# A change to a kernel

A Trainium2 kernel in Tile for eight cores. Each change is traced through the code before it is run; then its result is given, and at the end why.

## The reference

~~~python
import jax, jax.numpy as jnp
from jax import lax
import numpy as np
D_MODEL = 1024
BATCH = 1
SEQ = 1024
DEPTH = 1
CHUNK = 64
D_MIX = D_MODEL
D_HGRN = D_MIX // 2
D_CONV = D_MIX - D_HGRN
HGRN_HEAD_DIM = 128
HGRN_HEADS = D_HGRN // HGRN_HEAD_DIM
CONV_WIDTH = 3
CONV_GROUPS = 8
EPS = 1e-6
IN_COLS = 4 * D_HGRN + 4 * D_CONV
kernel_name = "hgrn2_shortconv_parallel_hybrid"
def rmsnorm(x, g):
    xf = x.astype(jnp.float32)
    y = xf * lax.rsqrt(jnp.mean(xf * xf, axis=-1, keepdims=True) + EPS)
    return (y * g.astype(jnp.float32)).astype(x.dtype)
def grouped_rmsnorm(x, g, n_groups):
    bsz, s, w = x.shape
    xf = x.astype(jnp.float32).reshape(bsz, s, n_groups, w // n_groups)
    y = xf * lax.rsqrt(jnp.mean(xf * xf, axis=-1, keepdims=True) + EPS)
    return (y.reshape(bsz, s, w) * g.astype(jnp.float32)).astype(x.dtype)
def hgrn2_chunkwise(q, log_f, k, v):
    bsz, s, h, dk = q.shape
    dv = v.shape[-1]
    nc = s // CHUNK
    def split(t):
        return t.reshape(bsz, nc, CHUNK, h, t.shape[-1]).transpose(0, 3, 1, 2, 4)
    q, log_f, k, v = (split(t).astype(jnp.float32) for t in (q, log_f, k, v))
    b = jnp.cumsum(log_f, axis=3)
    g = b[..., -1:, :]
    q_dec = q * jnp.exp(b)
    k_inv = k * jnp.exp(-b)
    k_end = k * jnp.exp(g - b)
    causal = jnp.tril(jnp.ones((CHUNK, CHUNK), dtype=bool))
    scores = jnp.einsum('bhnck,bhnsk->bhncs', q_dec, k_inv)
    scores = jnp.where(causal, scores, 0.0)
    o_intra = jnp.einsum('bhncs,bhnsv->bhncv', scores, v)
    chunk_update = jnp.einsum('bhnsk,bhnsv->bhnkv', k_end, v)
    chunk_decay = jnp.exp(g[..., 0, :])
    def step(state, inp):
        dec, upd = inp
        return dec[..., None] * state + upd, state
    s0 = jnp.zeros((bsz, h, dk, dv), jnp.float32)
    _, s_before = lax.scan(step, s0, (jnp.moveaxis(chunk_decay, 2, 0),
                                      jnp.moveaxis(chunk_update, 2, 0)))
    s_before = jnp.moveaxis(s_before, 0, 2)
    o_inter = jnp.einsum('bhnck,bhnkv->bhncv', q_dec, s_before)
    o = o_intra + o_inter
    return o.transpose(0, 2, 3, 1, 4).reshape(bsz, s, h, dv)
def causal_depthwise_conv(u, w):
    c = u.shape[-1]
    return lax.conv_general_dilated(
        u, w.astype(u.dtype)[:, None, :], window_strides=(1,),
        padding=[(CONV_WIDTH - 1, 0)],
        dimension_numbers=('NWC', 'WIO', 'NWC'), feature_group_count=c)
def setup_float32(seed: int = 0) -> dict:
    key = jax.random.key(0)
    ks = jax.random.split(key, 9)
    f32 = jnp.float32
    x = jax.random.normal(ks[0], (BATCH, SEQ, D_MODEL), f32)
    norm_gain = 1.0 + 0.02 * jax.random.normal(ks[1], (DEPTH, D_MODEL), f32)
    w_in = jax.random.normal(ks[2], (DEPTH, D_MODEL, IN_COLS), f32) * D_MODEL ** -0.5
    lb_logits = 1.0 + 0.1 * jax.random.normal(ks[3], (DEPTH + 1, D_HGRN), f32)
    conv_w = jax.random.normal(ks[4], (DEPTH, CONV_WIDTH, D_CONV), f32) * CONV_WIDTH ** -0.5
    hgrn_norm_gain = 1.0 + 0.02 * jax.random.normal(ks[5], (DEPTH, D_HGRN), f32)
    conv_norm_gain = 1.0 + 0.02 * jax.random.normal(ks[6], (DEPTH, D_CONV), f32)
    w_out = jax.random.normal(ks[7], (DEPTH, D_MIX, D_MODEL), f32) * D_MIX ** -0.5
    final_norm_gain = 1.0 + 0.02 * jax.random.normal(ks[8], (D_MODEL,), f32)
    return {"x": x, "norm_gain": norm_gain, "w_in": w_in, "lb_logits": lb_logits,
            "conv_w": conv_w, "hgrn_norm_gain": hgrn_norm_gain,
            "conv_norm_gain": conv_norm_gain, "w_out": w_out,
            "final_norm_gain": final_norm_gain}
def reference_float32(x, norm_gain, w_in, lb_logits, conv_w, hgrn_norm_gain,
              conv_norm_gain, w_out, final_norm_gain):
    bsz, s, _ = x.shape
    lower_bounds = jnp.cumsum(jax.nn.softmax(lb_logits.astype(jnp.float32), axis=0), axis=0)
    splits = [D_HGRN, 2 * D_HGRN, 3 * D_HGRN, 4 * D_HGRN,
              4 * D_HGRN + D_CONV, 4 * D_HGRN + 2 * D_CONV, 4 * D_HGRN + 3 * D_CONV]
    for l in range(DEPTH):
        h = rmsnorm(x, norm_gain[l])
        proj = jnp.einsum('bsd,dc->bsc', h, w_in[l])
        q, f_logit, i_in, z_a, u, gate_b, gate_c, z_b = jnp.split(proj, splits, axis=-1)
        lb = lower_bounds[l]
        f = lb + (1.0 - lb) * jax.nn.sigmoid(f_logit.astype(jnp.float32))
        log_f = jnp.log(f)
        k = 1.0 - f
        hs = (bsz, s, HGRN_HEADS, HGRN_HEAD_DIM)
        o_a = hgrn2_chunkwise(q.reshape(hs), log_f.reshape(hs), k.reshape(hs), i_in.reshape(hs))
        o_a = grouped_rmsnorm(o_a.reshape(bsz, s, D_HGRN).astype(x.dtype),
                              hgrn_norm_gain[l], HGRN_HEADS)
        o_a = o_a * jax.nn.silu(z_a)
        y_b = gate_b * causal_depthwise_conv(gate_c * u, conv_w[l])
        o_b = grouped_rmsnorm(y_b, conv_norm_gain[l], CONV_GROUPS) * jax.nn.silu(z_b)
        mixed = jnp.concatenate([o_a, o_b], axis=-1)
        x = x + jnp.einsum('bsc,cd->bsd', mixed, w_out[l])
    return rmsnorm(x, final_norm_gain)
_drawn_inputs = setup_float32
def setup_float32(seed=0):
    import zlib
    import numpy as np
    out = dict(_drawn_inputs(seed))
    spreads = {}
    factors = {}
    for name, (base, spread) in spreads.items():
        noise = np.random.default_rng([zlib.crc32(name.encode()), seed]).standard_normal(out[name].shape)
        drawn = base * np.exp(spread * noise) if base else spread * noise
        out[name] = __import__('jax').numpy.asarray(drawn.astype(out[name].dtype))
    for name, factor in factors.items():
        out[name] = (out[name] * factor).astype(out[name].dtype)
    return out
def setup_inputs():
    return {k: jnp.asarray(v).astype(jnp.bfloat16) for k, v in setup_float32(0).items()}
def reference(**inputs):
    out = reference_float32(**{k: v.astype(jnp.float32) for k, v in inputs.items()})
    return jax.tree.map(lambda v: v.astype(jnp.bfloat16), out)
~~~

## The kernel

This version passes the check below.

~~~python
import ml_dtypes
import numpy as np
import concourse.bass as bass
import concourse.tile as tile
from concourse import mybir
from concourse.kernels.custom_comms.operand import DstId, remote_transfer
from concourse.libnrt import (
    TRN2_NUM_CORES_PER_NODE,
    PhysicalAddress,
    get_dma_mask_from_physical,
    logical_to_physical_core_id,
)
NODE = TRN2_NUM_CORES_PER_NODE
FP = mybir.dt.float32
BF = mybir.dt.bfloat16
ACT = mybir.ActivationFunctionType
ALU = mybir.AluOpType
P = 128
T = 512
EPS = 1e-6
def input_shard_spec():
    pair = "hbm"
    return {
        "x": (None, ("core_a", "core_b"), None),
        "lb_logits": (None, pair),
        "conv_w": (None, None, pair),
        "hgrn_norm_gain": (None, pair),
        "conv_norm_gain": (None, pair),
    }
def _peer(node, lg, rank):
    src = logical_to_physical_core_id(lg, node, trn_type="TRN2")
    dst = logical_to_physical_core_id(lg - lg % 8 + rank, node, trn_type="TRN2")
    pa = PhysicalAddress.from_phys(dst)
    return DstId(rid=pa.rid, pnc=pa.pnc), get_dma_mask_from_physical(src, dst)
def _pick(mask, taken, n):
    free = [e for e in range(16) if (mask & ~taken) >> e & 1][:n]
    assert len(free) == n
    return sum(1 << e for e in free)
def kernel(tc: tile.TileContext, ins: dict, outs: list) -> None:
    nc = tc.nc
    x = ins["x"][0]
    w_in = ins["w_in"][0]
    w_out = ins["w_out"][0]
    out = outs[0][0]
    eye = np.eye(P, dtype=np.float32)
    s = np.arange(P)
    tri = (s[:, None] % 64 <= s[None, :64]).astype(np.float32)
    blk = (s[:, None] // 64 == s[None, :] // 64).astype(np.float32) / 64.0
    ctab = nc.inline_tensor(np.concatenate([eye, tri, blk], axis=1).astype(ml_dtypes.bfloat16), name="ctab")
    with (
        tc.sbuf_pool(name="sb", bufs=1) as sb,
        tc.psum_pool(name="ps", bufs=8) as ps,
    ):
        def bank(shape, dt=FP, name="bank"):
            return ps.tile(shape, dt, name=name, tag="bank")
        E = mybir.EngineType
        ms = tc.manual_schedule(engines={E.Activation, E.PE, E.DVE, E.Pool})
        ms.__enter__()
        nc.scalar.preload_act_table_set("silu_and_others")
        flat = lambda ap: ap.rearrange("p a c -> p (a c)")
        xt = []
        h_t = nc.tensor.partition_id() % 2
        xt = [sb.tile([P, 1024], BF, name=f"x{m}") for m in range(2)]
        nc.sync.dma_start(out=xt[0][:], in_=x[0:P, :])
        rows_g = sb.tile([8, P], BF, name="rows_g")
        NR = 14
        rows = sb.tile([NR, P], BF, name="rows")
        cst = sb.tile([P, 320], BF, name="cst")
        warm = sb.tile([P, T], BF, name="warm")
        nc.vector.memset(warm[:], 0.0)
        nc.scalar.dma_start(out=cst[:], in_=ctab[:, :])
        nc.scalar.dma_start(out=rows_g[:], in_=ins["norm_gain"][0].rearrange("(r c) -> r c", c=P))
        nc.scalar.dma_start(out=xt[1][:], in_=x[P : 2 * P, :])
        nc.scalar.dma_start(out=rows[0:4, :], in_=ins["lb_logits"].rearrange("l (i c) -> (l i) c", c=P))
        nc.gpsimd.dma_start(out=rows[4:6, :], in_=ins["hgrn_norm_gain"].rearrange("l (i c) -> (l i) c", c=P))
        nc.gpsimd.dma_start(out=rows[6:8, :], in_=ins["conv_norm_gain"].rearrange("l (i c) -> (l i) c", c=P))
        nc.gpsimd.dma_start(out=rows[8:14, :], in_=ins["conv_w"][0].rearrange("j (i c) -> (j i) c", c=P))
        ident = cst[:, 0:128]
        tri2 = cst[:, 128:192]
        blkones = cst[:, 192:320]
        pid = nc.sync.partition_id()
        h_s = pid % 2
        col = dict(q=0, f=1, i=2, za=3, u=4, b=5, c=6, zb=7)
        w_v = w_in.rearrange("(k p) c -> p k c", p=P)
        W = {g: sb.tile([P, 8, 256], BF, name=f"w_{g}") for g in col}
        def load_w(g):
            nc.sync.dma_start(out=W[g][:], in_=w_v[:, :, bass.ds(h_s * 256 + col[g] * 512, 256)])
        for g in ("f", "i", "q", "u", "c", "b", "zb", "za"):
            load_w(g)
        wo = sb.tile([P, 8, 1024], BF, name="wo")
        def load_wo(which):
            for n in which:
                row = ((h_s * 2 + n % 4) % 4) * P + n // 4 * 512
                nc.sync.dma_start(out=wo[:, n, :], in_=w_out[bass.ds(row, P), :])
        PK = 264
        pk = sb.tile([P, PK], BF, name="pk")
        s_in = sb.tile([P, 3, PK], BF, name="s_in")
        mix_in = [sb.tile([P, 2, P], BF, name=f"mix_in{i}") for i in range(2)]
        rb = sb.tile([P, 8, 1024], BF, name="rb")
        coll = tc.collective(
            replica_groups=[list(range(8))],
            shared_outs=[s_in[:], mix_in[0][:], mix_in[1][:], rb[:]],
            sems=13,
        )
        cc = coll.__enter__()
        sem_s = cc.sems[0]
        sem_m = cc.sems[1:3]
        sem_o = [None] + list(cc.sems[3:10])
        sem_h = [None] + list(cc.sems[10:13])
        def arms():
            for arm in tc.SwitchCoreId([mybir.EngineType.Pool], n=4 * NODE):
                yield arm.node_id_4 & 1, arm.logical, arm.logical % 8
        zero = sb.tile([P, PK], BF, name="zero")
        nc.gpsimd.memset(zero[:], 0.0)
        nc.gpsimd.memset(pk[:], 0.0)
        ones = sb.tile([P, P], BF, name="ones")
        nc.vector.memset(ones[:], 1.0 / P)
        unit = sb.tile([P, P], BF, name="unit")
        nc.vector.memset(unit[:], 1.0)
        nhalf = sb.tile([P, 1], FP, name="nhalf")
        nc.gpsimd.memset(nhalf[:], -0.5)
        epst = sb.tile([P, 1], FP, name="epst")
        nc.vector.memset(epst[:], EPS)
        reset = sb.tile([P, 2, P], BF, name="reset")
        nc.vector.memset(reset[:], 1.0)
        nc.vector.memset(reset[:, :, 0:1], 0.0)
        sc = sb.tile([P, 4, P], BF, name="sc")
        nc.vector.memset(sc[:], 0.0)
        par_g = sb.tile([P, 8], FP, name="par_g")
        par = sb.tile([P, NR], FP, name="par")
        gain_a = lambda i: par[:, 4 + i : 5 + i]
        gain_b = lambda i: par[:, 6 + i : 7 + i]
        cw = lambda j, i: par[:, 8 + 2 * j + i : 9 + 2 * j + i]
        lbd = sb.tile([P, 5, 2], FP, name="lbd")
        fa = lambda i: lbd[:, 2, i : i + 1]
        fb = lambda i: lbd[:, 3, i : i + 1]
        nfb = lambda i: lbd[:, 4, i : i + 1]
        hT = sb.tile([P, 8, 256], BF, name="hT")
        ss = sb.tile([P, 4], FP, name="ss")
        rs = sb.tile([P, 2], FP, name="rs")
        diag = [sb.tile([P, P], BF, name=f"diag{m}") for m in range(2)]
        junk = [sb.tile([P, 1024], BF, name=f"junk{m}") for m in range(2)]
        wb = bank([P, T])
        for _ in range(3):
            nc.tensor.matmul(wb[:], warm[:, 0:P], warm[:], start=True, stop=True)
        def stat(m, cut):
            nc.scalar.activation(
                junk[m][:, 0:cut], xt[m][:, 0:cut], ACT.Square, scale=1.0 / 32, accum_out=ss[:, m : m + 1])
            if cut < 1024:
                nc.vector.scalar_tensor_tensor(
                    junk[m][:, cut:], xt[m][:, cut:], 1.0 / 1024, xt[m][:, cut:], ALU.mult, ALU.mult,
                    accum_out=ss[:, m + 2 : m + 3])
        def root(m, cut):
            c = ss[:, m : m + 1]
            if cut < 1024:
                nc.vector.tensor_scalar(c, c, ss[:, m + 2 : m + 3], EPS, ALU.add, ALU.add)
            else:
                nc.vector.tensor_scalar(c, c, EPS, None, ALU.add)
            nc.gpsimd.tensor_tensor(rs[:, m : m + 1], c, nhalf[:], ALU.pow)
        pp = bank([P, 32], BF)
        def trans(m):
            for k in range(8):
                nc.tensor.matmul(
                    tp[2 * m + k // 4][:, k % 4, :], xt[m][:, k * P : (k + 1) * P], ident, start=True, stop=True)
        def evac_dve(m, k, n):
            nc.vector.tensor_tensor(
                hT[:, k : k + n, m * P : (m + 1) * P], tp[2 * m + k // 4][:, k % 4 : k % 4 + n, :],
                par_g[:, k : k + n].unsqueeze(2).to_broadcast([P, n, P]), ALU.mult)
        def evac_act(m, k):
            nc.scalar.activation(
                hT[:, k, m * P : (m + 1) * P], tp[2 * m + k // 4][:, k % 4, :], ACT.Copy, scale=par_g[:, k : k + 1])
        th = sb.tile([P, T], FP, name="th")
        lf = sb.tile([P, T], FP, name="lf")
        kk = sb.tile([P, T], FP, name="kk")
        b = sb.tile([P, 4, P], FP, name="b")
        be = sb.tile([P, 4, P], FP, name="be")
        enb = sb.tile([P, T], FP, name="enb")
        eb = sb.tile([P, 4, P], FP, name="eb")
        kinv = sb.tile([P, T], BF, name="kinv")
        rsb = sb.tile([P, 256], BF, name="rsb")
        tp = [bank([P, 4, P]) for _ in range(4)]
        CUT = 640
        stat(0, CUT)
        nc.tensor.transpose(pp[:, 0:8], rows_g[:], cst[0:8, 0:8])
        trans(0)
        nc.vector.tensor_copy(par_g[:], pp[:, 0:8])
        root(0, CUT)
        evac_dve(0, 0, 4)
        stat(1, 1024)
        trans(1)
        evac_dve(0, 4, 4)
        evac_dve(1, 0, 4)
        root(1, 1024)
        for k in (6, 7):
            evac_act(1, k)
        evac_dve(1, 4, 2)
        nc.vector.tensor_scalar(diag[0][:], ident, rs[:, 0:1], None, ALU.mult)
        nc.vector.tensor_scalar(diag[1][:], ident, rs[:, 1:2], None, ALU.mult)
        nc.tensor.transpose(pp[:, 8 : 8 + NR], rows[:], cst[0:NR, 0:NR])
        nc.vector.tensor_copy(par[:], pp[:, 8 : 8 + NR])
        nc.vector.tensor_sub(lbd[:, 0, :], par[:, 0:2], par[:, 2:4])
        def raw(k):
            return hT[:, k, :]
        def full(k):
            return hn[:, k, :]
        def proj(acc, g, i, rhs, ks=range(8)):
            for k in ks:
                nc.tensor.matmul(acc, W[g][:, k, i * P : (i + 1) * P], rhs(k), start=(k == 0), stop=(k == 7))
        rs_ps = bank([P, 256])
        f_ps = [bank([P, 256]) for _ in range(2)]
        for k in (0, 1, 2, 3, 6, 4, 5, 7):
            nc.tensor.matmul(f_ps[0][:], W["f"][:, k, 0:P], raw(k), start=(k == 0), stop=(k == 7))
        for m in range(2):
            nc.tensor.matmul(rs_ps[:, m * P : (m + 1) * P], unit[:], diag[m][:], start=True, stop=True)
        proj(f_ps[1][:], "f", 1, raw)
        nc.scalar.copy(rsb[:], rs_ps[:])
        nc.scalar.activation(lbd[:, 1, :], lbd[:, 0, :], ACT.Tanh, scale=0.5)
        v_ps = bank([P, 2, 256])
        for m in range(2):
            for k in range(8):
                nc.tensor.matmul(v_ps[:, m, :], hT[:, k, m * P : (m + 1) * P], W["i"][:, k, :], start=(k == 0), stop=(k == 7))
        for i in range(2):
            sl = slice(i * 256, (i + 1) * 256)
            nc.vector.tensor_tensor(th[:, sl], f_ps[i][:], rsb[:], ALU.mult)
            nc.scalar.activation(th[:, sl], th[:, sl], ACT.Tanh, scale=0.5)
            if i == 0:
                nc.vector.tensor_scalar(lbd[:, 2, :], lbd[:, 1, :], 0.25, 0.75, ALU.mult, ALU.add)
                nc.vector.tensor_scalar(lbd[:, 3, :], lbd[:, 1, :], -0.25, 0.25, ALU.mult, ALU.add)
                nc.vector.tensor_scalar(lbd[:, 4, :], lbd[:, 1, :], 0.25, -0.25, ALU.mult, ALU.add)
        xr = sb.tile([P, 1024], BF, name="xr")
        fg = sb.tile([P, 1024], BF, name="fg")
        hn = sb.tile([P, 8, 256], BF, name="hn")
        rs2 = sb.tile([P, 256], BF, name="rs2")
        nc.gpsimd.tensor_tensor(rs2[:], rsb[:], rsb[:], ALU.mult)
        for k in range(8):
            nc.gpsimd.tensor_tensor(hn[:, k, :], hT[:, k, :], rsb[:], ALU.mult)
        over_heads = lambda row: row.unsqueeze(1).to_broadcast([P, 2, 256])
        heads = lambda ap: ap.rearrange("p (i t) -> p i t", i=2)
        nc.scalar.preload_act_table_set("natural_log_exp_and_others")
        halves = [(slice(i * 256, (i + 1) * 256), slice(2 * i, 2 * i + 2)) for i in range(2)]
        for i, (sl, s2) in enumerate(halves):
            nc.scalar.activation(lf[:, sl], th[:, sl], ACT.Ln, bias=fa(i), scale=fb(i))
            nc.vector.tensor_scalar(kk[:, sl], th[:, sl], nfb(i), fb(i), ALU.mult, ALU.add)
        dcw = sb.tile([P, 6, P], BF, name="dcw")
        for j in range(3):
            for i in range(2):
                nc.vector.tensor_scalar(dcw[:, 2 * j + i, :], ident, cw(j, i), None, ALU.mult)
        v = sb.tile([P, 2, 256], BF, name="v")
        def save_v(m):
            nc.scalar.activation(v[:, m, :], v_ps[:, m, :], ACT.Copy, scale=rs[:, m : m + 1])
        q_ps = bank([P, 2, 256])
        for i in range(2):
            proj(q_ps[:, i, :], "q", i, raw)
        for sl, s2 in halves:
            nc.vector.tensor_tensor_scan(flat(b[:, s2, :]), flat(reset[:]), lf[:, sl], 0.0, ALU.mult, ALU.add)
            nc.vector.tensor_tensor(be[:, s2, :], b[:, s2, :], b[:, s2, 63:64].to_broadcast([P, 2, P]), ALU.subtract)
        for i, (sl, s2) in enumerate(halves):
            save_v(i)
            nc.scalar.activation(enb[:, sl], flat(be[:, s2, :]), ACT.Exp, scale=-1.0)
            nc.vector.tensor_mul(kinv[:, sl], kk[:, sl], enb[:, sl])
        nc.scalar.activation(flat(eb[:]), flat(be[:]), ACT.Exp)
        e63 = sb.tile([P, 4], FP, name="e63")
        nc.scalar.activation(e63[:], b[:, :, 63], ACT.Exp)
        u_p = bank([P, 2, 256])
        for i in range(2):
            proj(u_p[:, i, :], "u", i, raw)
        c_p = bank([P, 2, 256])
        kT_ps = bank([P, 4, P], BF)
        for n in range(4):
            nc.tensor.transpose(kT_ps[:, n, :], kinv[:, n * P : (n + 1) * P], ident)
        proj(c_p[:, 0, :], "c", 0, raw, range(5))
        kT = sb.tile([P, 4, P], BF, name="kT")
        nc.scalar.copy(kT[:], kT_ps[:])
        us = sb.tile([P, 2, 256], BF, name="us")
        ebr = sb.tile([P, 2, 256], FP, name="ebr")
        nc.gpsimd.tensor_tensor(ebr[:], heads(flat(eb[:])), over_heads(rsb[:]), ALU.mult)
        G = sb.tile([P, 2], FP, name="G")
        nc.vector.tensor_mul(G[:], eb[:, 0::2, 127], e63[:, 1::2])
        nc.vector.tensor_tensor(us[:], u_p[:], over_heads(rs2[:]), ALU.mult)
        up = bank([P, 4, P])
        for n in range(4):
            nc.tensor.matmul(up[:, n, :], kT[:, n, :], v[:, n % 2, n // 2 * P : (n // 2 + 1) * P], start=True, stop=True)
        proj(c_p[:, 0, :], "c", 0, raw, range(5, 8))
        proj(c_p[:, 1, :], "c", 1, raw)
        t0 = sb.tile([P, 2, P], FP, name="t0")
        t1 = sb.tile([P, 2, P], FP, name="t1")
        X = sb.tile([P, 2, P], BF, name="X")
        nc.vector.tensor_copy(t0[:], up[:, 0::2, :])
        for i in range(2):
            nc.scalar.activation(X[:, i, :], t0[:, i, :], ACT.Copy, scale=G[:, i : i + 1])
            nc.vector.scalar_tensor_tensor(t1[:, i, :], t0[:, i, :], G[:, i : i + 1], up[:, 2 * i + 1, :], ALU.mult, ALU.add)
        pf = sb.tile([P, 4], FP, name="pf")
        nc.gpsimd.tensor_copy(pf[:, 0::2], e63[:, 0::2])
        nc.gpsimd.tensor_tensor(pf[:, 1::2], e63[:, 0::2], G[:], ALU.mult)
        nc.gpsimd.tensor_tensor(pk[:, 260:262], pf[:, 1::2], eb[:, 1::2, 127], ALU.mult)
        for i in range(2):
            nc.vector.tensor_scalar(pk[:, i * P : (i + 1) * P], t1[:, i, :], eb[:, 2 * i + 1, 127:128], None, ALU.mult)
        nc.vector.tensor_mul(pk[:, 256:260].rearrange("p (i c) -> p i c", i=2), c_p[:, :, 254:], us[:, :, 254:])
        qd = sb.tile([P, 4, P], BF, name="qd")
        nc.vector.tensor_mul(heads(flat(qd[:])), q_ps[:], ebr[:])
        for node, lg, r in arms():
            tr, taken = [], 0
            for d in (1, 2, 3):
                dst, mask = _peer(node, lg, (r + 2 * d) % 8)
                mk = _pick(mask, taken, 4)
                taken |= mk
                tr.append(remote_transfer(
                    dst_ids=[dst], dma_engine_mask=mk, remote_sem=sem_s.sem,
                    src=pk[:] if r + 2 * d < 8 else zero[:], dst=s_in[:, d - 1, :]))
            cc.remote_dma_fused(tr)
        nc.gpsimd.memset(xr[:, 0:1], 0.0)
        nc.sync.dma_start(out=xr[:], in_=x[bass.ds(h_s * P, P), :])
        load_wo([4, 5, 0, 1])
        nc.sync.dma_start(out=fg[:], in_=ins["final_norm_gain"][None, :].to_broadcast([P, 1024]))
        load_wo([6, 7, 2, 3])
        cc.wait_inc(sem_s, 12, acquire=[s_in[:]])
        b_p = bank([P, 2, 256])
        proj(b_p[:, 0, :], "b", 0, full)
        sd_ps = bank([P, 4, 64])
        sf_ps = bank([64, 4, 64])
        for n in range(4):
            lo, hi = kinv[:, n * P : n * P + 64], kinv[:, n * P + 64 : (n + 1) * P]
            nc.tensor.matmul(sd_ps[0:64, n, :], lo, qd[:, n, 0:64], start=True, stop=True)
            nc.tensor.matmul(sd_ps[64:128, n, :], hi, qd[:, n, 64:], start=True, stop=True)
            nc.tensor.matmul(sf_ps[:, n, :], lo, qd[:, n, 64:], start=True, stop=True)
        nc.scalar.copy(sc[0:64, :, 64:], sf_ps[:])
        qf = sb.tile([P, 4, P], BF, name="qf")
        nc.gpsimd.tensor_tensor(qf[:], qd[:], pf[:].unsqueeze(2).to_broadcast([P, 4, P]), ALU.mult)
        for lo in (0, 64):
            part = slice(lo, lo + 64)
            nc.vector.tensor_tensor(
                sc[part, :, part], sd_ps[part], tri2[part].unsqueeze(1).to_broadcast([64, 4, 64]), ALU.mult)
        cu = sb.tile([P, 2, 258], BF, name="cu")
        nc.vector.tensor_mul(cu[:, :, 2:], c_p[:], us[:])
        dd = sb.tile([P, 2, 2], FP, name="dd")
        nc.gpsimd.tensor_copy(dd[:, 0, :], s_in[:, 0, 260:262])
        nc.gpsimd.tensor_tensor(dd[:, 1, :], s_in[:, 0, 260:262], s_in[:, 1, 260:262], ALU.mult)
        nc.vector.tensor_copy(cu[:, :, 0:2], s_in[:, 0, 256:260].rearrange("p (i c) -> p i c", i=2))
        sums = [sb.tile([P, 2, P], BF, name=f"sums{j}") for j in range(2)]
        for j in range(2):
            for i in range(2):
                c = slice(i * P, (i + 1) * P)
                nc.vector.scalar_tensor_tensor(
                    sums[j][:, i, :], s_in[:, j + 1, c], dd[:, j, i : i + 1], sums[0][:, i, :] if j else s_in[:, 0, c],
                    ALU.mult, ALU.add)
        t_b = bank([P, 12])
        t_p = [t_b[:, 0:4].rearrange("p (a c) -> p a c", c=1), t_b[:, 4:12].rearrange("p (a c) -> p a c", c=2)]
        y_ps = bank([P, 2, 256])
        zb_p = [bank([P, 256]) for _ in range(2)]
        o_ps = bank([P, T])
        r_b = bank([P, 4, P])
        za_p = bank([P, 2, 256])
        r_p = [bank([P, 4, P]), r_b]
        proj(b_p[:, 1, :], "b", 1, full)
        bs = sb.tile([P, 2, 256], FP, name="bs")
        nc.scalar.copy(bs[:], b_p[:])
        for i in range(2):
            for j in range(3):
                nc.tensor.matmul(y_ps[:, i, :], dcw[:, 2 * j + i, :], cu[:, i, j : j + 256], start=(j == 0), stop=(j == 2))
        yb = sb.tile([P, T], BF, name="yb")
        nc.vector.tensor_mul(heads(yb[:]), y_ps[:], bs[:])
        sq_b = sb.tile([P, T], BF, name="sq_b")
        nc.vector.tensor_mul(sq_b[:], yb[:], yb[:])
        blkc = lambda n: slice(n * P, (n + 1) * P)
        for n in range(4):
            nc.tensor.matmul(
                o_ps[:, blkc(n)], v[:, n % 2, n // 2 * P : (n // 2 + 1) * P], sc[:, n, :], start=(n == 0), stop=False, skip_group_check=True)
        for i in range(2):
            nc.tensor.matmul(o_ps[:, blkc(2 * i + 1)], X[:, i, :], qd[:, 2 * i + 1, :], start=False, stop=False, skip_group_check=True)
        for i in range(2):
            nc.tensor.matmul(
                o_ps[:, i * 256 : (i + 1) * 256], sums[1][:, i, :], flat(qf[:, 2 * i : 2 * i + 2, :]),
                start=False, stop=(i == 1), skip_group_check=True)
        sq_a = sb.tile([P, T], BF, name="sq_a")
        nc.scalar.activation(sq_a[:], o_ps[:], ACT.Square)
        lt = [sb.tile([P, 4, g], FP, name=f"lt{g}") for g in (1, 2)]
        rt = sb.tile([P, 4, 2], BF, name="rt")
        rw = [sb.tile([P, 4, g, P // g], BF, name=f"rw{g}") for g in (1, 2)]
        og = sb.tile([P, T], FP, name="og")
        def means(ab):
            sq, col_ = ((sq_a, ones[:, 0:1]) if ab == 0 else (sq_b, blkones[:, 0:P:64]))
            for n in range(4):
                nc.tensor.matmul(t_p[ab][:, n, :], sq[:, blkc(n)], col_, start=True, stop=True)
        def spread(ab):
            for n in range(4):
                nc.tensor.matmul(
                    r_p[ab][:, n, :], flat(rw[ab][:, n]), ident, start=(n == 0), stop=(n == 3), skip_group_check=True)
        cols = [slice(0, 320), slice(320, 640), slice(640, 896), slice(896, 1024)]
        acc = [o_ps[:, 0:320], flat(r_p[0][:])[:, 0:320], y_ps[:, 1, :]]
        def residual(copy, n):
            copy(acc[n], xr[:, cols[n]])
        on = [sb.tile([P, T], BF, name=f"on{ab}") for ab in range(2)]
        def on1(i):
            c = halves[i][0]
            nc.vector.scalar_tensor_tensor(on[1][:, c], yb[:, c], gain_b(i), flat(r_p[1][:])[:, c], ALU.mult, ALU.mult)
        proj(zb_p[0][:], "zb", 0, full, range(4))
        means(1)
        proj(zb_p[0][:], "zb", 0, full, range(4, 8))
        means(0)
        nc.scalar.activation(lt[1][:], t_p[1], ACT.Ln, bias=epst[:])
        nc.scalar.activation(rt[:], lt[1][:], ACT.Exp, scale=-0.5)
        nc.scalar.activation(lt[0][:], t_p[0], ACT.Ln, bias=epst[:])
        nc.scalar.activation(rw[0][:, :, 0, :], lt[0][:].to_broadcast([P, 4, P]), ACT.Exp, scale=-0.5)
        nc.scalar.preload_act_table_set("silu_and_others")
        for i in range(2):
            nc.vector.tensor_scalar(og[:, i * 256 : (i + 1) * 256], o_ps[:, i * 256 : (i + 1) * 256], gain_a(i), None, ALU.mult)
        nc.vector.tensor_copy(rw[1][:], rt[:].unsqueeze(3).to_broadcast([P, 4, 2, 64]))
        residual(nc.vector.tensor_copy, 2)
        proj(zb_p[1][:], "zb", 1, full)
        spread(1)
        spread(0)
        on1(0)
        on1(1)
        residual(nc.vector.tensor_copy, 0)
        nc.vector.tensor_mul(on[0][:], og[:], flat(r_p[0][:]))
        for i in range(2):
            proj(za_p[:, i, :], "za", i, full)
        sz = [sb.tile([P, T], BF, name=f"sz{ab}") for ab in range(2)]
        mix = [sb.tile([P, T], BF, name=f"mix{ab}") for ab in range(2)]
        for ab in (1, 0):
            for i in range(2):
                sl = halves[i][0]
                nc.scalar.activation(sz[ab][:, sl], (za_p[:, i, :], zb_p[i][:])[ab], ACT.Silu)
                nc.vector.tensor_mul(mix[ab][:, sl], on[ab][:, sl], sz[ab][:, sl])
            if ab:
                residual(nc.vector.tensor_copy, 1)
        for node, lg, r in arms():
            dst, mask = _peer(node, lg, r ^ 1)
            for ab in (1, 0):
                tr, taken = [], 0
                for i in range(2):
                    mk = _pick(mask, taken, 8)
                    taken |= mk
                    c0 = i * 256 + (1 - r % 2) * P
                    tr.append(remote_transfer(
                        dst_ids=[dst], dma_engine_mask=mk, remote_sem=sem_m[ab].sem,
                        src=mix[ab][:, c0 : c0 + P], dst=mix_in[ab][:, i, :]))
                cc.remote_dma_fused(tr)
        nc.scalar.preload_act_table_set("natural_log_exp_and_others")
        pid_a = nc.scalar.partition_id()
        for ab in (1, 0):
            cc.wait_inc(sem_m[ab], 16, acquire=[mix_in[ab][:]])
        y = sb.tile([P, 1024], BF, name="y")
        yss = sb.tile([P, 9], FP, name="yss")
        yj = sb.tile([P, 1024], BF, name="yj")
        yo = sb.tile([P, 1024], BF, name="yo")
        acc.append(bank([P, 128])[:])
        nc.tensor.matmul(acc[3], ident, xr[:, cols[3]], start=True, stop=False, skip_group_check=True)
        def add_rows(lhsT, n):
            for a, c in zip(acc, cols):
                nc.tensor.matmul(a, lhsT, wo[:, n, c], start=False, stop=False, skip_group_check=True)
        for ab in (1, 0):
            for i in range(2):
                add_rows(mix[ab][:, bass.ds(h_t * P + i * 256, P)], 4 * ab + i)
        for i in range(2):
            add_rows(mix_in[1][:, i, :], 6 + i)
        for n, (a, c) in enumerate(zip(acc, cols)):
            for i in range(2):
                nc.tensor.matmul(a, mix_in[0][:, i, :], wo[:, 2 + i, c], start=False, stop=(i == 1), skip_group_check=True)
            nc.scalar.activation(yj[:, c], a, ACT.Square, scale=1.0 / 32, accum_out=yss[:, n : n + 1])
            nc.vector.tensor_tensor(y[:, c], a, fg[:, c], ALU.mult)
            if n < 3:
                nc.gpsimd.tensor_tensor(yss[:, 4 + n : 5 + n], yss[:, n : n + 1], yss[:, 3 + n : 4 + n] if n else epst[:], ALU.add)
        nc.scalar.activation(yss[:, 7:8], yss[:, 3:4], ACT.Ln, bias=yss[:, 6:7])
        nc.scalar.activation(yss[:, 8:9], yss[:, 7:8], ACT.Exp, scale=-0.5)
        lr = [slice(0, 512), slice(512, 1024)]
        for c in lr:
            nc.vector.tensor_scalar(yo[:, c], y[:, c], yss[:, 8:9], None, ALU.mult)
        ms.__exit__(None, None, None)
        via = {6: 3, 7: 5}
        back = {3: 6, 5: 7}
        for node, lg, r in arms():
            if r == 0:
                for k in (1, 2, 3):
                    for c, sem in zip(lr, (sem_h[k], sem_o[k])):
                        cc.wait_inc(sem, 16, acquire=[rb[:, k, c]])
                for k in range(4, 8):
                    cc.wait_inc(sem_o[k], 16 if k == 6 else 8, acquire=[rb[:, k, :]])
            else:
                def send(to, n, src, slot, sem):
                    dst, mask = _peer(node, lg, to)
                    cc.remote_dma_fused([remote_transfer(
                        dst_ids=[dst], dma_engine_mask=_pick(mask, 0, n), remote_sem=sem.sem, src=src, dst=slot)])
                if r < 4:
                    for c, sem in zip(lr, (sem_h[r], sem_o[r])):
                        send(0, 16, yo[:, c], rb[:, r, c], sem)
                else:
                    send(via.get(r, 0), 16 if r == 7 else 8, yo[:], rb[:, r, :], sem_o[r])
                if r in back:
                    k = back[r]
                    cc.wait_inc(sem_o[k], 8 if r == 3 else 16, acquire=[rb[:, k, :]])
                    send(0, 16 if r == 3 else 8, rb[:, k, :], rb[:, k, :], sem_o[k])
        coll.__exit__(None, None, None)
        def store(eng, idx, k, c, src):
            eng.dma_start(out=out[k * P : (k + 1) * P, c], in_=src, cond=(idx == 0))
        full_row = slice(0, 1024)
        sp, act = (nc.sync, pid), (nc.scalar, pid_a)
        store(*sp, 0, lr[0], yo[:, lr[0]])
        store(*act, 0, lr[1], yo[:, lr[1]])
        for q, k, n in ((sp, 1, 0), (act, 1, 1), (sp, 2, 0), (act, 3, 0), (sp, 4, 2), (act, 2, 1), (sp, 3, 1), (act, 5, 2), (sp, 6, 2), (act, 7, 2)):
            c = (lr + [full_row])[n]
            store(*q, k, c, rb[:, k, c])
~~~

## The check

Each version is built for the chip and then run in the instruction-level simulator with its race detector on. The run must end, and the outputs must be finite and agree with the reference within bounds. A version can fail by a data race, a semaphore race, a deadlock, NaN or inf, wrong values, a read of memory that it has not written, or a refusal by the build. The simulator fills memory that was never written with NaN and refuses most reads of bytes that still belong to an earlier tile. Tile gives a tile its slot at its first write; tiles of one tag take their slots in the order in which the code first writes them, while other ready work may be reordered; a deadlock over slots is found when the kernel is built.

## Change 1, to the kernel above

~~~diff
--- before.py
+++ after.py
@@ -292,7 +292,7 @@
         pf = sb.tile([P, 4], FP, name="pf")
         nc.gpsimd.tensor_copy(pf[:, 0::2], e63[:, 0::2])
         nc.gpsimd.tensor_tensor(pf[:, 1::2], e63[:, 0::2], G[:], ALU.mult)
-        nc.gpsimd.tensor_tensor(pk[:, 260:262], pf[:, 1::2], eb[:, 1::2, 127], ALU.mult)
+        nc.gpsimd.tensor_tensor(pk[:, 260:264].bitcast(FP), pf[:, 1::2], eb[:, 1::2, 127], ALU.mult)
         for i in range(2):
             nc.vector.tensor_scalar(pk[:, i * P : (i + 1) * P], t1[:, i, :], eb[:, 2 * i + 1, 127:128], None, ALU.mult)
         nc.vector.tensor_mul(pk[:, 256:260].rearrange("p (i c) -> p i c", i=2), c_p[:, :, 254:], us[:, :, 254:])
@@ -326,22 +326,20 @@
         nc.scalar.copy(sc[0:64, :, 64:], sf_ps[:])
         qf = sb.tile([P, 4, P], BF, name="qf")
         nc.gpsimd.tensor_tensor(qf[:], qd[:], pf[:].unsqueeze(2).to_broadcast([P, 4, P]), ALU.mult)
+        cu = sb.tile([P, 2, 258], BF, name="cu")
+        nc.vector.tensor_mul(cu[:, :, 2:], c_p[:], us[:])
         for lo in (0, 64):
             part = slice(lo, lo + 64)
             nc.vector.tensor_tensor(
                 sc[part, :, part], sd_ps[part], tri2[part].unsqueeze(1).to_broadcast([64, 4, 64]), ALU.mult)
-        cu = sb.tile([P, 2, 258], BF, name="cu")
-        nc.vector.tensor_mul(cu[:, :, 2:], c_p[:], us[:])
-        dd = sb.tile([P, 2, 2], FP, name="dd")
-        nc.gpsimd.tensor_copy(dd[:, 0, :], s_in[:, 0, 260:262])
-        nc.gpsimd.tensor_tensor(dd[:, 1, :], s_in[:, 0, 260:262], s_in[:, 1, 260:262], ALU.mult)
         nc.vector.tensor_copy(cu[:, :, 0:2], s_in[:, 0, 256:260].rearrange("p (i c) -> p i c", i=2))
         sums = [sb.tile([P, 2, P], BF, name=f"sums{j}") for j in range(2)]
         for j in range(2):
             for i in range(2):
                 c = slice(i * P, (i + 1) * P)
                 nc.vector.scalar_tensor_tensor(
-                    sums[j][:, i, :], s_in[:, j + 1, c], dd[:, j, i : i + 1], sums[0][:, i, :] if j else s_in[:, 0, c],
+                    sums[j][:, i, :], sums[0][:, i, :] if j else s_in[:, 2, c],
+                    s_in[:, 1 - j, 260 + 2 * i : 262 + 2 * i].bitcast(FP), s_in[:, 1 - j, c],
                     ALU.mult, ALU.add)
         t_b = bank([P, 12])
         t_p = [t_b[:, 0:4].rearrange("p (a c) -> p a c", c=1), t_b[:, 4:12].rearrange("p (a c) -> p a c", c=2)]
@@ -393,6 +391,8 @@
         def on1(i):
             c = halves[i][0]
             nc.vector.scalar_tensor_tensor(on[1][:, c], yb[:, c], gain_b(i), flat(r_p[1][:])[:, c], ALU.mult, ALU.mult)
+        for i in range(2):
+            nc.vector.tensor_scalar(og[:, i * 256 : (i + 1) * 256], o_ps[:, i * 256 : (i + 1) * 256], gain_a(i), None, ALU.mult)
         proj(zb_p[0][:], "zb", 0, full, range(4))
         means(1)
         proj(zb_p[0][:], "zb", 0, full, range(4, 8))
@@ -402,16 +402,14 @@
         nc.scalar.activation(lt[0][:], t_p[0], ACT.Ln, bias=epst[:])
         nc.scalar.activation(rw[0][:, :, 0, :], lt[0][:].to_broadcast([P, 4, P]), ACT.Exp, scale=-0.5)
         nc.scalar.preload_act_table_set("silu_and_others")
-        for i in range(2):
-            nc.vector.tensor_scalar(og[:, i * 256 : (i + 1) * 256], o_ps[:, i * 256 : (i + 1) * 256], gain_a(i), None, ALU.mult)
         nc.vector.tensor_copy(rw[1][:], rt[:].unsqueeze(3).to_broadcast([P, 4, 2, 64]))
         residual(nc.vector.tensor_copy, 2)
+        residual(nc.vector.tensor_copy, 0)
         proj(zb_p[1][:], "zb", 1, full)
         spread(1)
         spread(0)
         on1(0)
         on1(1)
-        residual(nc.vector.tensor_copy, 0)
         nc.vector.tensor_mul(on[0][:], og[:], flat(r_p[0][:]))
         for i in range(2):
             proj(za_p[:, i, :], "za", i, full)
@@ -423,7 +421,7 @@
                 nc.scalar.activation(sz[ab][:, sl], (za_p[:, i, :], zb_p[i][:])[ab], ACT.Silu)
                 nc.vector.tensor_mul(mix[ab][:, sl], on[ab][:, sl], sz[ab][:, sl])
             if ab:
-                residual(nc.vector.tensor_copy, 1)
+                residual(nc.scalar.copy, 1)
         for node, lg, r in arms():
             dst, mask = _peer(node, lg, r ^ 1)
             for ab in (1, 0):
@@ -452,11 +450,11 @@
         for ab in (1, 0):
             for i in range(2):
                 add_rows(mix[ab][:, bass.ds(h_t * P + i * 256, P)], 4 * ab + i)
-        for i in range(2):
-            add_rows(mix_in[1][:, i, :], 6 + i)
         for n, (a, c) in enumerate(zip(acc, cols)):
-            for i in range(2):
-                nc.tensor.matmul(a, mix_in[0][:, i, :], wo[:, 2 + i, c], start=False, stop=(i == 1), skip_group_check=True)
+            for ab in (1, 0):
+                for i in range(2):
+                    nc.tensor.matmul(
+                        a, mix_in[ab][:, i, :], wo[:, 4 * ab + 2 + i, c], start=False, stop=(ab == 0 and i == 1), skip_group_check=True)
             nc.scalar.activation(yj[:, c], a, ACT.Square, scale=1.0 / 32, accum_out=yss[:, n : n + 1])
             nc.vector.tensor_tensor(y[:, c], a, fg[:, c], ALU.mult)
             if n < 3:
~~~

### Trace

**Step 1. Hunks in order.**
(a) The Pool product goes to `pk[:, 260:264].bitcast(FP)` instead of bf16 columns 260:262.
(b) `cu` and its multiply move above the two `sc` mask products on VectorE.
(c) `dd` and its two Pool instructions go. `sums` is rewritten over `s_in` with fp32 pointer scalars read from `s_in[:, 1 - j, 260 + 2 * i : 262 + 2 * i]`.
(d) The two `og` products, reading `o_ps`, move up before the `zb` projections.
(e) `residual(nc.vector.tensor_copy, 0)`, writing `o_ps[:, 0:320]`, moves before `on1`.
(f) Residual 1, writing `r_p[0]` columns 0:320, moves from VectorE to ScalarE.
(g) The `mix_in[1]` matmuls move from `add_rows` into the per-column loop.

**Step 2. Does the fp32 field fit and align?**
`PK = 264`, so a `pk` row has 528 bytes. Columns 260:264 are bytes 520 to 527, which are two fp32 words, and 520 is a multiple of 4. The inputs `pf[:, 1::2]` and `eb[:, 1::2, 127]` are both [P, 2] fp32, matching the output view. Pool touches SBUF only.

In `s_in` the slot stride is 528 bytes. Slot 1 at column 260 is byte 528 + 520 = 1048, and at column 262 it is 1052; slot 0 gives 520 and 524. All divide by 4. The partition pitch is 3 × 528 = 1584 bytes, or 396 words, so the view divides evenly. Each scalar slice of two bf16 columns becomes [P, 1] fp32. These offsets satisfy the element-size alignment rule in the Trainium skill's "SBUF — State Buffer".

**Step 3. Who writes those bytes before they are read or sent?**
`nc.gpsimd.memset(pk[:], 0.0)` covers the row. The product then writes 260:264 and VectorE writes 0:256 and 256:260, so the neighbours do not overlap. The sends use `src=pk[:] if r + 2 * d < 8 else zero[:]` with the full width, so all four scalar columns travel. `zero` viewed as fp32 is 0.0.

On arrival, `cc.wait_inc(sem_s, 12, acquire=[s_in[:]])` precedes every read of `s_in`. The three transfers take 4 engines each, which agrees with 12, and none of that changed.

**Step 4. Can the low half of an fp32 word, seen as bf16, do harm?**
Columns 260 and 262 now hold low mantissa bits, and some will have a bf16 exponent of all ones. The printed reads of `s_in` as bf16 are `s_in[:, 0, 256:260]` and columns 0:256. The scalar columns are read only through the fp32 view. The transfer has bf16 on both ends, so there is no cast. Whether the simulator inspects copied values for NaN is not in the printed lines; this remains a residual risk.

**Step 5. Does the new recurrence give the same sum?**
Call the slots S0, S1, S2 with decays d0, d1.
The old code computed sums[0] = S1·d0 + S0 and sums[1] = S2·d0·d1 + sums[0].

New code, j = 0: in0 is `s_in[:, 2, c]`, the scalar is at slot 1, in1 is `s_in[:, 1, c]`. This gives S2·d1 + S1.
j = 1: in0 is `sums[0][:, i, :]`, the scalar is at slot 0, in1 is `s_in[:, 0, c]`. This gives (S2·d1 + S1)·d0 + S0, the same polynomial.

For i = 0 the scalar columns are 260:262 and for i = 1 they are 262:264, in the order of the product's two outputs. The consumer still takes `sums[1]`. For core r = 0 all slots are zero, and the result is 0.

The decay was rounded to bf16 before and now is not; the bf16 rounding of `sums[0]` stays. `sums[0]` is fully written, for both i, before j = 1 reads it, and Tile inserts the same-engine wait. All operands start at partition 0, so the quadrant hazard of "VectorE: DVE Perf Modes" does not arise. No remaining line names `dd`.

**Step 6. Can moving `cu` up block VectorE?**
It reads `c_p` and `us`. Every `c_p` matmul stands on PE before the `X` and `t1` work, and `us` was written earlier on VectorE. The `pk` product already read `c_p` and `us`. Columns 0:2 of `cu` are still filled by the later copy, before the `y_ps` matmuls. The move frees `c_p` sooner and changes no first write of a bank.

**Step 7. `og` moved up.**
The `o_ps` group's last matmul, with `stop=(i == 1)`, is on PE before the zb projection. It needs `v`, `sc`, `X`, `qd`, `sums[1]` and `qf`, all written earlier in the VectorE, ScalarE or Pool streams. `og` needs no zb, means or spread result, so no cycle forms. `sq_a` on ScalarE reads the same bank; Tile orders two engines on one bank of a tensor.

**Step 8. Does residual 0 destroy something still needed?**
Readers of the old `o_ps` are `sq_a` (ScalarE, earlier in code) and both `og` halves (VectorE, now earlier still). `means(0)` reads `sq_a` in SBUF, not the bank. The write waits for `sq_a` and for the `xr` DMA, which the sync queue issues well before.

For the later `start=False` matmuls the written-bits must be set over columns 0:320. The n = 0 matmul clears the bank, then n = 0 to 3 set all 512 columns, and VectorE writes leave the bits alone. The seed is therefore added to.

**Step 9. Residual 1 on ScalarE.**
`acc[1]` is `r_p[0]` columns 0:320. Its last reader is `on[0] = og * r_p[0]` on VectorE, earlier in code than the copy, so the write must wait for VectorE. That multiply needs `spread(0)`, which needs `rw[0]`, produced on ScalarE before the Silu section. VectorE reaches `on[0]` without needing any `sz`, so the wait ends.

The copy takes bf16 from SBUF and writes fp32 to PSUM, which is a 4-byte write and legal for ScalarE. Copy is a filler function in every table set, so "silu_and_others" suffices. `spread(0)` set all 512 columns' bits, as in step 8. The next Silu for ab = 0 merely follows it.

**Step 10. The regrouped tail matmuls.**
The index `4 * ab + 2 + i` gives 6, 7 for ab = 1 and 2, 3 for ab = 0, the old pairs. For n = 0 PE issues four matmuls into `o_ps`, then ScalarE and VectorE read it while PE goes on to `r_p[0]`. n = 2 uses `y_ps` and n = 3 its own bank, so no bank is shared between a read and a running write. `stop` falls only on ab = 0, i = 1, the last of each column. Both waits on `sem_m` precede in code, and `acc[3]` still opens with `start=True`.

**Step 11. Bank slots.**
The order of first writes is unchanged: b_p, sd, sf, y, o, zb0, t_b, zb1, r_b, r_p[0], za, acc[3]. The moved VectorE reads wait on no later bank, so no new slot cycle appears.

**Step 12. Weighing.**
No certain fault was found. The riskiest new access is the fp32 scalar read out of the bf16 `s_in`. It is closed by the width-264 row, the write to `pk[:, 260:264].bitcast(FP)` and the `acquire=[s_in[:]]` wait. The remaining doubt is a finiteness check on copied bf16 bit patterns, and the handling of the bitcast view. The forecast is a pass.

Verdict before the run: it passes the check (chance of passing: 84 in 100).

### Result

The version produced NaN or inf.

~~~text
concourse.bass_interp.WorkerFailure: Worker process crashed during simulation: 4 (exit code 1)
Worker 4 raised bass_rust.NonfiniteError: pk_139 has 3 nan elements, 0.00887784090909091%
~~~

## Trying a fix

Step 4 named this risk. The tile `pk`, 128 × 264 bf16 elements, has 3 NaN, 0.00887784% of 33792: low halves of the fp32 words in 260:264. Repair: declare `pk`, `zero`, `s_in` fp32 and view the payload as bf16, so decays stay fp32.

~~~diff
--- before.py
+++ after.py
@@ -93,7 +93,7 @@
                 row = ((h_s * 2 + n % 4) % 4) * P + n // 4 * 512
                 nc.sync.dma_start(out=wo[:, n, :], in_=w_out[bass.ds(row, P), :])
-        PK = 264
-        pk = sb.tile([P, PK], BF, name="pk")
-        s_in = sb.tile([P, 3, PK], BF, name="s_in")
+        PK = 132
+        pk = sb.tile([P, PK], FP, name="pk")
+        s_in = sb.tile([P, 3, PK], FP, name="s_in")
         mix_in = [sb.tile([P, 2, P], BF, name=f"mix_in{i}") for i in range(2)]
         rb = sb.tile([P, 8, 1024], BF, name="rb")
@@ -111,5 +111,5 @@
             for arm in tc.SwitchCoreId([mybir.EngineType.Pool], n=4 * NODE):
                 yield arm.node_id_4 & 1, arm.logical, arm.logical % 8
-        zero = sb.tile([P, PK], BF, name="zero")
+        zero = sb.tile([P, PK], FP, name="zero")
         nc.gpsimd.memset(zero[:], 0.0)
         nc.gpsimd.memset(pk[:], 0.0)
@@ -293,8 +293,10 @@
         nc.gpsimd.tensor_copy(pf[:, 0::2], e63[:, 0::2])
         nc.gpsimd.tensor_tensor(pf[:, 1::2], e63[:, 0::2], G[:], ALU.mult)
-        nc.gpsimd.tensor_tensor(pk[:, 260:264].bitcast(FP), pf[:, 1::2], eb[:, 1::2, 127], ALU.mult)
-        for i in range(2):
-            nc.vector.tensor_scalar(pk[:, i * P : (i + 1) * P], t1[:, i, :], eb[:, 2 * i + 1, 127:128], None, ALU.mult)
-        nc.vector.tensor_mul(pk[:, 256:260].rearrange("p (i c) -> p i c", i=2), c_p[:, :, 254:], us[:, :, 254:])
+        nc.gpsimd.tensor_tensor(pk[:, 130:132], pf[:, 1::2], eb[:, 1::2, 127], ALU.mult)
+        for i in range(2):
+            nc.vector.tensor_scalar(
+                pk[:, i * 64 : (i + 1) * 64].bitcast(BF), t1[:, i, :], eb[:, 2 * i + 1, 127:128], None, ALU.mult)
+        nc.vector.tensor_mul(
+            pk[:, 128:130].bitcast(BF).rearrange("p (i c) -> p i c", i=2), c_p[:, :, 254:], us[:, :, 254:])
         qd = sb.tile([P, 4, P], BF, name="qd")
         nc.vector.tensor_mul(heads(flat(qd[:])), q_ps[:], ebr[:])
@@ -333,12 +335,12 @@
             nc.vector.tensor_tensor(
                 sc[part, :, part], sd_ps[part], tri2[part].unsqueeze(1).to_broadcast([64, 4, 64]), ALU.mult)
-        nc.vector.tensor_copy(cu[:, :, 0:2], s_in[:, 0, 256:260].rearrange("p (i c) -> p i c", i=2))
+        nc.vector.tensor_copy(cu[:, :, 0:2], s_in[:, 0, 128:130].bitcast(BF).rearrange("p (i c) -> p i c", i=2))
         sums = [sb.tile([P, 2, P], BF, name=f"sums{j}") for j in range(2)]
         for j in range(2):
             for i in range(2):
-                c = slice(i * P, (i + 1) * P)
+                c = slice(i * 64, (i + 1) * 64)
                 nc.vector.scalar_tensor_tensor(
-                    sums[j][:, i, :], sums[0][:, i, :] if j else s_in[:, 2, c],
-                    s_in[:, 1 - j, 260 + 2 * i : 262 + 2 * i].bitcast(FP), s_in[:, 1 - j, c],
+                    sums[j][:, i, :], sums[0][:, i, :] if j else s_in[:, 2, c].bitcast(BF),
+                    s_in[:, 1 - j, 130 + i : 131 + i], s_in[:, 1 - j, c].bitcast(BF),
                     ALU.mult, ALU.add)
         t_b = bank([P, 12])
~~~

An fp32 word over two payload values takes its exponent from the odd bf16 element, so it is finite when that element is; the decays are true fp32. Row bytes (528), offsets, transfers and engine counts stay. The new risks are the narrowing `bitcast(BF)` on fp32 slices and a second fault hidden behind the first, such as in the moved residuals. Both look small. Chance of passing: 86 in 100.

The patched version passed the check.

The pass confirms that the NaN came from the dtype of the view through which the row was read: with `pk`, `zero` and `s_in` in fp32, the check is quiet. It was not run on a chip. The row keeps its 528 bytes and the decays their place at byte 520, so this quiets the check and alters no value. Nothing of the change is given up and no order is added. The moved instructions passed only together, so none is proven singly.

## Why change 1 failed

The rule that decides is the check's: no NaN or inf may turn up, and a value is judged in the dtype through which it is seen. The reader is likely the send `src=pk[:]`, which took the whole row as bf16; the message names no instruction. Before the change the product was written to 260:262 as bf16, and 262:264 kept the memset zeros.

Only the checker objects: the printed send has bf16 at both ends, so on a chip it would copy bytes, and arithmetic reads them as fp32.

The trace in hindsight. Step 4 met the cause and let it go. It says that some low halves "will have a bf16 exponent of all ones", then lists only the bf16 reads of `s_in` and leaves the question as a "residual risk". It calls the transfer bf16 on both ends, yet does not count the send, `src=pk[:]`, as a bf16 read of all 264 columns on the sending core. Its remark that there is no cast answers what the copy does to the bytes, not what the checker sees in them.

The count was available: 128 × 2 = 256 halves at about 1 in 256 each, so roughly one such half on each core that sends live data.

Step 12 then says "No certain fault was found" and closes the access with width, writer and wait, none of which bears on the dtype through which the send reads the row. It names the scalar read of `s_in` as the riskiest access, while the fault shows on the writing side; the finiteness check that decided the run appears there only as a "remaining doubt". Steps 2, 3 and 5 hold. The patched version answers the point that they leave open, the dtype through which the send reads the row.

To carry over. When a change packs fp32 words into a tile declared bf16, ask whether any whole-tile access, such as a remote send, still reads those bytes as bf16 under a checker that rejects NaN, and count how many raw halves could carry an all-ones exponent.
